# A change to a kernel

A Trainium2 kernel in Tile for eight cores. Each change is traced through the code before it is run; then its result is given, and at the end why.

## The inputs

From the reference program:

~~~python
D_MODEL = 1024
BATCH = 1
SEQ = 512
DEPTH = 1
SB_HEADS = 8
SB_HEAD_DIM = 64
SB_BLOCK = 128
DN_HEADS = 4
DN_KEY_DIM = 128
DN_VALUE_DIM = 128
DN_CONV = 4
DN_CHUNK = 64
D_FF = 2816
N_MOD = 9
EPS = 1e-6
SB_W = SB_HEADS * SB_HEAD_DIM
DN_QK_W = DN_HEADS * DN_KEY_DIM
DN_V_W = DN_HEADS * DN_VALUE_DIM
IN_SPLITS = (SB_W, SB_W, SB_W, DN_QK_W, DN_QK_W, DN_V_W, DN_V_W, DN_HEADS, DN_HEADS, D_MODEL, D_MODEL)
IN_WIDTH = 3 * SB_W + 2 * DN_QK_W + 2 * DN_V_W + 2 * DN_HEADS + 2 * D_MODEL
kernel_name = "hybrid_stickbreak_gdn_macaron_adaln"
_drawn_inputs = setup_float32
def setup_float32(seed: int = 0) -> dict:
    key = jax.random.key(0)
    ks = jax.random.split(key, 24)
    nrm = lambda k, shape, fan_in: jax.random.normal(k, shape, jnp.float32) * (fan_in ** -0.5)
    gain = lambda k, shape: 1.0 + 0.02 * jax.random.normal(k, shape, jnp.float32)
    dt = jnp.exp(jax.random.uniform(ks[14], (DEPTH, DN_HEADS), jnp.float32, np.log(1e-3), np.log(1e-1)))
    return {
        "x": jax.random.normal(ks[0], (BATCH, SEQ, D_MODEL), jnp.float32),
        "c": jax.random.normal(ks[1], (BATCH, D_MODEL), jnp.float32),
        "w_ada": nrm(ks[2], (DEPTH, D_MODEL, N_MOD * D_MODEL), D_MODEL),
        "b_ada": 0.02 * jax.random.normal(ks[3], (DEPTH, N_MOD * D_MODEL), jnp.float32),
        "g_ffn1": gain(ks[4], (DEPTH, D_MODEL)),
        "w_ffn1_in": nrm(ks[5], (DEPTH, D_MODEL, 2 * D_FF), D_MODEL),
        "w_ffn1_out": nrm(ks[6], (DEPTH, D_FF, D_MODEL), D_FF),
        "g_mix": gain(ks[7], (DEPTH, D_MODEL)),
        "w_in": nrm(ks[8], (DEPTH, D_MODEL, IN_WIDTH), D_MODEL),
        "g_q_sb": gain(ks[9], (DEPTH, SB_HEAD_DIM)),
        "g_k_sb": gain(ks[10], (DEPTH, SB_HEAD_DIM)),
        "w_conv": nrm(ks[11], (DEPTH, DN_CONV, 2 * DN_QK_W + DN_V_W), DN_CONV),
        "a_log": jnp.log(jax.random.uniform(ks[12], (DEPTH, DN_HEADS), jnp.float32, 1.0, 16.0)),
        "dt_bias": dt + jnp.log(-jnp.expm1(-dt)),
        "g_dn_out": gain(ks[13], (DEPTH, DN_VALUE_DIM)),
        "w_up_sb": nrm(ks[15], (DEPTH, SB_W, D_MODEL), SB_W),
        "w_up_dn": nrm(ks[16], (DEPTH, DN_V_W, D_MODEL), DN_V_W),
        "w_out": nrm(ks[17], (DEPTH, D_MODEL, D_MODEL), D_MODEL),
        "g_ffn2": gain(ks[18], (DEPTH, D_MODEL)),
        "w_ffn2_in": nrm(ks[19], (DEPTH, D_MODEL, 2 * D_FF), D_MODEL),
        "w_ffn2_out": nrm(ks[20], (DEPTH, D_FF, D_MODEL), D_FF),
    }
def setup_float32(seed=0):
    import zlib
    import numpy as np
    out = dict(_drawn_inputs(seed))
    spreads = {}
    factors = {'g_ffn1': 6.603,
     'g_mix': 5.443,
     'g_q_sb': 32.003,
     'g_k_sb': 32.314,
     'g_dn_out': 24.198,
     'g_ffn2': 21.437}
    for name, (base, spread) in spreads.items():
        noise = np.random.default_rng([zlib.crc32(name.encode()), seed]).standard_normal(out[name].shape)
        drawn = base * np.exp(spread * noise) if base else spread * noise
        out[name] = __import__('jax').numpy.asarray(drawn.astype(out[name].dtype))
    for name, factor in factors.items():
        out[name] = (out[name] * factor).astype(out[name].dtype)
    return out
def setup_inputs():
    return {k: jnp.asarray(v).astype(jnp.bfloat16) for k, v in setup_float32(0).items()}
~~~

## The kernel

This version passes the check below.

~~~python
import numpy as np
import ml_dtypes
import concourse.bass as bass
import concourse.tile as tile
from concourse import mybir
bf = mybir.dt.bfloat16
f32 = mybir.dt.float32
AF = mybir.ActivationFunctionType
ALU = mybir.AluOpType
ACT_E = mybir.EngineType.Activation
SP_E = mybir.EngineType.SP
G8 = [list(range(8))]
EPS = 1e-6
FK = [(0, 128), (128, 128), (256, 96)]
def input_shard_spec():
    ax = ("core_a", "core_b", "hbm")
    return {
        "w_ffn1_out": (None, ax, None),
        "w_ffn2_out": (None, ax, None),
        "w_ada": (None, ax, None),
        "c": (None, ax),
    }
BANKS = dict(
    pma=[0], pmb=[4], tp=[1, 2, 3, 4], rp=[5], pB=[6], rp2=[4], hp=[4], pab=[0, 5, 6, 1], pa=[2], pb=[3],
    po=[0, 5, 6, 1, 2, 3, 0, 5], pr=[6, 1], pq=[4], pf=[4, 2], wps=[5], wpt=[1],
    pba=[1], pk0=[0], pk1=[4], pk2=[5], pqk=[7], pvz=[6], pgb=[2], pgc=[1], pc=[3], pss=[1], pkk=[4],
    pD0=[1], pD1=[4], pP=[2], ptk=[0], pkq=[5], ptv=[3], pqn=[6], pks=[0], prr=[5], pvt=[3],
    zp=[7, 6, 0], lp=[6, 7, 0], pY=[2, 1], pM=[4], pE=[2], pS=[1], pO=[3], pf_=[4], pys=[2],
    pus=[6], pud=[4], pw=[7])
def _consts():
    i = np.arange(128)
    ident = np.eye(128)
    incl = (i[:, None] <= i[None, :]) * 1.0
    ut = (i[:, None] > i[None, :]) * 1.0
    blk = ((i[:, None] // 64) == (i[None, :] // 64)) * 1.0
    sel = np.zeros((128, 128))
    sel[64 + np.arange(64), np.arange(64)] = 1.0
    nmask = np.where(i[:, None] < i[None, :], 0.0, -1e30)
    lv = []
    for b in (1, 2, 4, 8, 16, 32, 64):
        jb, ib = i[:, None] // b, i[None, :] // b
        lv.append(-1.0 * ((jb % 2 == 0) & (ib == jb + 1)))
    arr = np.concatenate([ident, incl, ut, blk, sel, nmask] + lv + [ident] * 4 + [-ident], axis=1)
    return arr.astype(ml_dtypes.bfloat16), incl.astype(np.float32)
def kernel(tc, ins, outs):
    nc = tc.nc
    V, S, P, T = nc.vector, nc.scalar, nc.gpsimd, nc.tensor
    out = outs[0]
    cb_np, cf_np = _consts()
    cb_d = nc.inline_tensor(cb_np, name="cst_b")
    cf_d = nc.inline_tensor(cf_np, name="cst_f")
    with tc.sbuf_pool(name="sb", bufs=1) as pool, tc.psum_pool(name="ps", bufs=1) as pp, \
            tc.manual_schedule(engines={ACT_E, SP_E, mybir.EngineType.PE, mybir.EngineType.DVE}):
        def st(shape, dt, name, tag=None):
            return pool.tile(shape, dt, name=name, tag=tag or name)
        uses = {}
        def ps(shape, dt, name):
            seq = BANKS[name]
            uses[name] = uses.get(name, -1) + 1
            return pp.tile(shape, dt, name=name, tag="b%d" % seq[uses[name] % len(seq)])
        def mm(o, l, r, a, z, skip=False):
            T.matmul(o, lhsT=l, rhs=r, start=a, stop=z, skip_group_check=skip)
        def keep_warm(rhs, n, name="wps"):
            wps = ps([128, 512], f32, name)
            for _ in range(n):
                mm(wps[:, 0:rhs.shape[1]], rhs[:, 0:128], rhs, True, True)
        def after(load, trig):
            tc.add_manual_dep(load.ins, trig.ins.name,
                              mybir.DependencyInfo(mybir.DependencyClass.Sync, mybir.DependencyReason.DATA),
                              reason="load yields the DMA queues to the exchange")
        D = nc.sync.dma_start
        S.preload_act_table_set("natural_log_exp_and_others")
        ccol = st([128, 1], bf, "ccol")
        D(out=ccol[:], in_=ins["c"].rearrange("o p -> p o"))
        wa = st([128, 9216], bf, "wa", "t_wa")
        D(out=wa[:, 0:2048], in_=ins["w_ada"][0][:, 0:2048])
        cb = st([128, cb_np.shape[1]], bf, "cb")
        ident = cb[:, 0:128]
        m_incl, m_ut, m_blk, m_sel, m_neg = (cb[:, 128 * k:128 * k + 128] for k in range(1, 6))
        lvm = [cb[:, 768 + 128 * k:896 + 128 * k] for k in range(7)]
        ident4 = cb[:, 768 + 896:768 + 896 + 512]
        nident = cb[:, 2176:2304]
        xt = st([128, 4, 1024], bf, "xt", "t_xt")
        xsrc = ins["x"][0].rearrange("(b p) d -> p b d", p=128)
        S.dma_start(out=cb[:, 0:128], in_=cb_d[:, 0:128])
        D(out=xt[:, 0], in_=xsrc[:, 0])
        S.dma_start(out=xt[:, 1], in_=xsrc[:, 1])
        D(out=xt[:, 2], in_=xsrc[:, 2])
        S.dma_start(out=xt[:, 3], in_=xsrc[:, 3])
        rows = st([96, 128], bf, "rows")
        rows2 = st([14, 128], bf, "rows2")
        for k, n in enumerate(("g_ffn1", "g_mix", "g_ffn2")):
            D(out=rows[8 * k:8 * k + 8], in_=ins[n][0].rearrange("(k p) -> k p", p=128))
        D(out=rows[24:96], in_=ins["b_ada"][0].rearrange("(k p) -> k p", p=128))
        pid = nc.sync.partition_id()
        h = pid // 2
        par = pid % 2
        oth = (1 - par) * 64
        w1 = st([128, 8, 2, 352], bf, "w1", "t_w")
        w1s = ins["w_ffn1_in"][0].rearrange("(k p) n -> p k n", p=128)
        w1o = st([128, 3, 1024], bf, "w1o", "t_wo")
        nhalf = st([128, 4], f32, "nhalf")
        phalf = st([128, 4], f32, "phalf")
        ones = st([128, 128], bf, "ones")
        onesf = st([128, 128], f32, "onesf")
        epst = st([128, 1], f32, "epst")
        one1 = st([128, 1], f32, "one1")
        epf = st([128, 1], f32, "epf")
        V.memset(ones[:], 1.0)
        V.memset(epst[:], EPS)
        V.memset(one1[:], 1.0)
        V.memset(onesf[:], 1.0)
        P.memset(phalf[:], 0.5)
        P.memset(epf[:], 16.0 * 128.0 * EPS * EPS)
        zeros = st([128, 512], bf, "zeros")
        P.memset(zeros[:], 0.0)
        cs = st([128, 4], f32, "cs")
        chl = st([128, 2], bf, "chl")
        S.activation(cs[:, 0:1], ccol[:], AF.Exp, scale=-1.0)
        V.tensor_scalar(cs[:, 1:2], cs[:, 0:1], 1.0, None, op0=ALU.add)
        V.reciprocal(cs[:, 2:3], cs[:, 1:2])
        V.tensor_tensor(cs[:, 3:4], cs[:, 2:3], ccol[:], op=ALU.mult)
        V.tensor_copy(chl[:, 0:1], cs[:, 3:4])
        V.tensor_tensor(chl[:, 1:2], cs[:, 3:4], chl[:, 0:1], op=ALU.subtract)
        def ada(b0, b1, name):
            nb = b1 - b0
            pm = ps([128, nb, 2], f32, "pm" + name)
            for b in range(nb):
                mm(pm[:, b], wa[:, 128 * (b0 + b):128 * (b0 + b) + 128], chl[:], True, True)
            mine = st([128, nb], f32, "mm" + name)
            V.tensor_reduce(mine[:], pm[:], axis=mybir.AxisListType.X, op=ALU.add)
            every = st([128, 8, nb], f32, "me" + name)
            with tc.collective(replica_groups=G8, shared_outs=[every[:]], sems=1) as cc:
                inc = cc.remote_dma_broadcast_einops(every[:], mine[:], remote_sem=cc.sems[0],
                                                     repeat="R p f -> S p R f")
                cc.wait_inc(cc.sems[0], inc, acquire=[every[:]])
                trig = cc.last_trigger
            return every, trig
        def ada_sum(every, nb, name):
            red = st([128, nb], f32, "mr" + name)
            V.tensor_reduce(red[:], every[:].rearrange("p r b -> p b r"), axis=mybir.AxisListType.X, op=ALU.add)
            return red
        ev0, trig_a = ada(0, 16, "a")
        for q in range(4):
            for ab in (0, 1):
                dl = D(out=w1[:, 2 * q:2 * q + 2, ab],
                       in_=w1s[:, 2 * q:2 * q + 2, bass.ds(pid * 352 + 2816 * ab, 352)])
                if q == 0 and ab == 0:
                    after(dl, trig_a)
        D(out=wa[:, 2048:9216], in_=ins["w_ada"][0][:, 2048:9216])
        D(out=cb[:, 128:], in_=cb_d[:, 128:])
        cvs = ins["w_conv"][0]
        D(out=rows2[0:4], in_=cvs[:, bass.ds(h * 128 + 512, 128)])
        D(out=rows2[4:8], in_=cvs[:, bass.ds(h * 128, 128)])
        D(out=rows2[8:12, 0:64], in_=cvs[:, bass.ds(h * 128 + oth + 1024, 64)])
        D(out=rows2[8:12, 64:128], in_=cvs[:, bass.ds(pid * 64 + 1024, 64)])
        D(out=rows2[12:13, 0:64], in_=ins["g_q_sb"][:, :])
        D(out=rows2[12:13, 64:128], in_=ins["g_k_sb"][:, :])
        D(out=rows2[13:14, 0:64], in_=ins["g_dn_out"][0:1, bass.ds(oth, 64)])
        D(out=rows2[13:14, 64:128], in_=ins["g_dn_out"][0:1, bass.ds(par * 64, 64)])
        xo = st([64, 1024], bf, "xo")
        D(out=xo[:], in_=ins["x"][0][bass.ds(pid * 64, 64), :])
        D(out=w1o[:, 0:2], in_=ins["w_ffn1_out"][0][0:256].rearrange("(k p) n -> p k n", p=128))
        D(out=w1o[0:96, 2], in_=ins["w_ffn1_out"][0][256:352])
        cf = st([128, 128], f32, "cf")
        D(out=cf[:], in_=cf_d[:, :])
        al = st([128, 2], bf, "al")
        D(out=al[:, 0:1], in_=ins["a_log"][0:1, bass.ds(h, 1)].partition_broadcast(128))
        D(out=al[:, 1:2], in_=ins["dt_bias"][0:1, bass.ds(h, 1)].partition_broadcast(128))
        wsrc = ins["w_in"][0].rearrange("(k p) n -> p k n", p=128)
        wkq = st([128, 8, 3, 128], bf, "wkq")
        wvz = st([128, 8, 128], bf, "wvz")
        wba = st([128, 8, 2], bf, "wba")
        wqk = st([128, 8, 128], bf, "wqk")
        wr = st([128, 8, 2, 128], bf, "wr")
        D(out=wba[:, :, 0:1], in_=wsrc[:, :, bass.ds(h + 3584, 1)])
        D(out=wba[:, :, 1:2], in_=wsrc[:, :, bass.ds(h + 3588, 1)])
        D(out=wkq[:, :, 0], in_=wsrc[:, :, bass.ds(h * 128 + 2048, 128)])
        D(out=wkq[:, :, 1], in_=wsrc[:, :, bass.ds(h * 128 + 1536, 128)])
        D(out=wkq[:, :, 2, 0:64], in_=wsrc[:, :, bass.ds(h * 128 + oth + 2560, 64)])
        D(out=wkq[:, :, 2, 64:128], in_=wsrc[:, :, bass.ds(pid * 64 + 2560, 64)])
        D(out=wvz[:, :, 0:64], in_=wsrc[:, :, bass.ds(pid * 64 + 1024, 64)])
        D(out=wvz[:, :, 64:128], in_=wsrc[:, :, bass.ds(pid * 64 + 3072, 64)])
        D(out=wqk[:, :, 0:64], in_=wsrc[:, :, bass.ds(pid * 64, 64)])
        D(out=wqk[:, :, 64:128], in_=wsrc[:, :, bass.ds(pid * 64 + 512, 64)])
        ss = st([128, 8], f32, "ss")
        V.memset(ss[:], 0.0)
        junk = st([128, 2, 1024], bf, "junk", "t_part0")
        rx = st([128, 4], f32, "rx")
        rB = st([128, 512], f32, "rB")
        def sqv(b, o, n, col):
            V.scalar_tensor_tensor(junk[:, 1, o:o + n], xt[:, b, o:o + n], 1.0, xt[:, b, o:o + n],
                                   op0=ALU.mult, op1=ALU.mult, accum_out=ss[:, col:col + 1])
        def gains(red, b0, jsh, jsc, gofs, name):
            g = st([128, 8], f32, "g" + name)
            t = st([128, 16], f32, "gt_" + name)
            V.tensor_tensor(t[:, 0:8], red[:, 8 * jsc - b0:8 * jsc - b0 + 8], vecs[:, 24 + 8 * jsc:32 + 8 * jsc], op=ALU.add)
            V.scalar_tensor_tensor(g[:], t[:, 0:8], 1.0, vecs[:, gofs:gofs + 8], op0=ALU.add, op1=ALU.mult)
            V.tensor_tensor(t[:, 8:16], red[:, 8 * jsh - b0:8 * jsh - b0 + 8], vecs[:, 24 + 8 * jsh:32 + 8 * jsh], op=ALU.add)
            return g, t[:, 8:16]
        S.activation(junk[:, 0], xt[:, 0], AF.Square, accum_out=ss[:, 0:1])
        sqv(1, 0, 1024, 1)
        sqv(3, 0, 1024, 3)
        S.activation(junk[:, 0, 0:512], xt[:, 2, 0:512], AF.Square, accum_out=ss[:, 2:3])
        sqv(2, 512, 512, 4)
        V.tensor_tensor(ss[:, 2:3], ss[:, 2:3], ss[:, 4:5], op=ALU.add)
        rp = ps([128, 128], bf, "rp")
        tps = []
        for j in range(4):
            tp = ps([128, 2, 512], bf, "tp")
            tps.append(tp)
        for b in (1, 0, 3, 2):
            for k in range(8):
                T.transpose(tps[k // 2][:, k % 2, 128 * b:128 * b + 128], xt[:, b, 128 * k:128 * k + 128], ident)
            if b == 3:
                T.transpose(rp[:, 0:96], rows[0:96, :], ident[0:96, 0:96])
        vecs = st([128, 128], f32, "vecs")
        V.tensor_copy(vecs[:, 0:96], rp[:, 0:96])
        S.activation(rx[:], ss[:, 0:4], AF.Ln, scale=1.0 / 1024, bias=epst[:])
        S.activation(rx[:], rx[:], AF.Exp, scale=-0.5)
        rxh = st([128, 2, 4], bf, "rxh")
        V.tensor_copy(rxh[:, 0], rx[:])
        V.tensor_tensor(rxh[:, 1], rx[:], rxh[:, 0], op=ALU.subtract)
        dgx = st([128, 2, 4, 128], bf, "dgx", "t_ggb")
        for i in (0, 1):
            V.tensor_tensor(dgx[:, i], ident.unsqueeze(1).to_broadcast([128, 4, 128]),
                            rxh[:, i].unsqueeze(2).to_broadcast([128, 4, 128]), op=ALU.mult)
        r0 = ada_sum(ev0, 16, "a")
        g1, s1 = gains(r0, 0, 0, 1, 0, "1")
        keep_warm(xt[:, 2, 0:512], 2)
        pB = ps([128, 512], f32, "pB")
        for i in (0, 1):
            mm(pB[:], ones[:], dgx[:, i].rearrange("p b t -> p (b t)"), i == 0, i == 1)
        S.copy(rB[:, 0:256], pB[:, 0:256])
        V.tensor_copy(rB[:, 256:512], pB[:, 256:512])
        u1 = st([128, 8, 512], bf, "u1", "t_u1")
        u1f = st([128, 2, 512], f32, "u1f", "t_part1")
        for k in range(8):
            V.scalar_tensor_tensor(u1f[:, k % 2], tps[k // 2][:, k % 2], g1[:, k:k + 1], rB[:], op0=ALU.mult, op1=ALU.mult)
            S.activation(u1[:, k], u1f[:, k % 2], AF.Identity, bias=s1[:, k:k + 1])
        S.preload_act_table_set("silu_and_others")
        def ffn(uk, win, wout, name, mid=None, gate=None):
            hid = st([128, 3, 512], bf, "hid" + name, "t_hid")
            sil = st([128, 3, 512], f32, "sil" + name, "t_sil")
            def act(m, w, pa, pb):
                S.activation(sil[0:w, m], pa[0:w], AF.Silu)
                V.tensor_tensor(hid[0:w, m], sil[0:w, m], pb[0:w], op=ALU.mult)
            acc = [ps([128, 512], f32, "pab") for _ in range(4)]
            for k in range(8):
                for i in range(4):
                    mm(acc[i][:], win[:, k, i % 2, 128 * (i // 2):128 * (i // 2) + 128], uk(k), k == 0, k == 7)
            act(0, 128, acc[0], acc[1])
            act(1, 128, acc[2], acc[3])
            pa = ps([128, 512], f32, "pa")
            pb = ps([128, 512], f32, "pb")
            for k in range(8):
                mm(pa[0:96], win[:, k, 0, 256:352], uk(k), k == 0, k == 7)
            for k in range(8):
                mm(pb[0:96], win[:, k, 1, 256:352], uk(k), k == 0, k == 7)
            act(2, 96, pa, pb)
            S.preload_act_table_set("natural_log_exp_and_others")
            parts = [st([128, 8, 4, 64], bf, "part%d%s" % (i, name), "t_part%d" % i) for i in (0, 1)]
            recvs = [st([128, 8, 4, 64], bf, "recv%d%s" % (i, name), "t_recv%d" % i) for i in (0, 1)]
            for grp in ((0, 1, 2, 3), (4, 5, 6, 7)):
                i = grp[0] // 4
                pos = [ps([128, 512], f32, "po") for _ in grp]
                for n in grp:
                    for k in (0, 1):
                        mm(pos[n % 4][:], wout[:, k, 128 * n:128 * n + 128], hid[:, k], k == 0, False)
                for n in grp:
                    mm(pos[n % 4][:], wout[0:96, 2, 128 * n:128 * n + 128], hid[0:96, 2], False, True)
                    src = pos[n % 4][:].rearrange("p (s t) -> p s t", s=8)
                    if n % 2 and gate is not None:
                        V.tensor_scalar(parts[i][:, :, n % 4], src, gate[:, n:n + 1], None, op0=ALU.mult)
                    elif n % 2:
                        V.tensor_copy(parts[i][:, :, n % 4], src)
                    else:
                        S.activation(parts[i][:, :, n % 4], src, AF.Copy,
                                     scale=1.0 if gate is None else gate[:, n:n + 1])
                if i == 0 and mid is not None:
                    mid()
            trigs = []
            with tc.collective(replica_groups=G8, shared_outs=[r[:] for r in recvs], sems=2) as cc:
                for i in (0, 1):
                    inc = cc.remote_dma_broadcast_einops(
                        recvs[i][:].rearrange("p r n t -> p r (n t)"), parts[i][:].rearrange("p r n t -> p r (n t)"),
                        remote_sem=cc.sems[i], rearrange="R p S f -> S p R f")
                    cc.wait_inc(cc.sems[i], inc, acquire=[recvs[i][:]])
                    trigs.append(cc.last_trigger)
            return recvs, trigs
        def bcn(ap, n=4):
            return ap.unsqueeze(2).to_broadcast([128, n, 64])
        def rsum(i, recvs, gate, hprev, hn):
            pr = ps([128, 4, 64], f32, "pr")
            for r in range(8):
                mm(pr[:], ident, recvs[i][:, r], r == 0, r == 7)
            if gate is None:
                V.tensor_tensor(hn[:, 4 * i:4 * i + 4], pr[:], hprev[:, 4 * i:4 * i + 4], op=ALU.add)
                return
            t = st([128, 4, 64], f32, "rt" + hn.name, "t_rt%d" % i)
            V.tensor_tensor(t[:], pr[:], bcn(gate[:, 4 * i:4 * i + 4]), op=ALU.mult)
            V.tensor_tensor(hn[:, 4 * i:4 * i + 4], t[:], hprev[:, 4 * i:4 * i + 4], op=ALU.add)
        def norm_gather(hn, g, s, name, produce):
            sq = st([128, 8, 64], bf, "sq" + name, "t_sq")
            hg = st([128, 8, 64], f32, "hg" + name, "t_hg")
            pq = ps([128, 64], f32, "pq")
            for i in (0, 1):
                produce(i)
                sl = slice(4 * i, 4 * i + 4)
                S.activation(sq[:, sl], hn[:, sl], AF.Square)
                P.tensor_tensor(hg[:, sl], hn[:, sl], bcn(g[:, sl]), op=ALU.mult)
            for k in range(8):
                mm(pq[:], ones[:], sq[:, k], k == 0, k == 7)
            keep_warm(sq[:].rearrange("p n t -> p (n t)"), 7)
            rb = st([128, 64], f32, "rb" + name, "t_rb")
            S.activation(rb[:], pq[:], AF.Ln, scale=1.0 / 1024, bias=epst[:])
            S.activation(rb[:], rb[:], AF.Exp, scale=-0.5)
            un = [st([128, 4, 64], bf, "un%d%s" % (i, name), "t_un%d" % i) for i in (0, 1)]
            ug = [st([128, 8, 4, 64], bf, "ug%d%s" % (i, name), "t_ug%d" % i) for i in (0, 1)]
            for i in (0, 1):
                sl = slice(4 * i, 4 * i + 4)
                V.tensor_tensor(hg[:, sl], hg[:, sl], rb[:].unsqueeze(1).to_broadcast([128, 4, 64]), op=ALU.mult)
                V.tensor_tensor(un[i][:], hg[:, sl], bcn(s[:, sl]), op=ALU.add)
            keep_warm(un[1][:].rearrange("p n t -> p (n t)"), 8)
            trig = None
            with tc.collective(replica_groups=G8, shared_outs=[ug[0][:], ug[1][:]], sems=2) as cc:
                for i in (0, 1):
                    inc = cc.remote_dma_broadcast_einops(
                        ug[i][:].rearrange("p r n t -> p r (n t)"), un[i][:].rearrange("p n t -> p (n t)"),
                        remote_sem=cc.sems[i], repeat="R p f -> S p R f")
                    cc.wait_inc(cc.sems[i], inc, acquire=[ug[i][:]])
                    trig = cc.last_trigger
            return (lambda k: ug[k // 4][:, :, k % 4]), ug, trig
        h0 = st([128, 8, 64], f32, "h0")
        md = {}
        def mid1():
            md["ev"] = ada(16, 72, "b")[0]
            rp2 = ps([128, 128], bf, "rp2")
            T.transpose(rp2[:, 0:14], rows2[0:14, :], ident[0:14, 0:14])
            V.tensor_copy(vecs[:, 96:110], rp2[:, 0:14])
            hp = ps([128, 8, 64], bf, "hp")
            for k in range(8):
                T.transpose(hp[:, k], xo[:, 128 * k:128 * k + 128], ident[0:64, 0:64])
            V.tensor_copy(h0[:], hp[:])
        rc1, trg1 = ffn(lambda k: u1[:, k], w1, w1o, "1", mid=mid1)
        r1 = ada_sum(md["ev"], 56, "b")
        for nm, j, sc in (("gt1", 2, 0.5), ("gt2", 5, 0.5), ("gt3", 8, 0.5)):
            g = st([128, 8], f32, nm)
            V.tensor_tensor(g[:], r1[:, 8 * j - 16:8 * j - 8], vecs[:, 24 + 8 * j:32 + 8 * j], op=ALU.add)
            V.tensor_scalar(g[:], g[:], sc, None, op0=ALU.mult)
            md[nm] = g
        md["2"] = gains(r1, 16, 3, 4, 8, "2")
        md["3"] = gains(r1, 16, 6, 7, 16, "3")
        gt1, gt2, gt3 = md["gt1"], md["gt2"], md["gt3"]
        dg = st([128, 12, 128], bf, "dg")
        for k in range(12):
            P.tensor_scalar(dg[:, k], ident, vecs[:, 96 + k:97 + k], None, op0=ALU.mult)
        gqk = st([128, 1], f32, "gqk")
        V.tensor_copy(gqk[:], vecs[:, 108:109])
        V.tensor_scalar(gqk[0:64], vecs[0:64, 108:109], 0.125, None, op0=ALU.mult)
        gdn = st([128, 1], f32, "gdn")
        V.tensor_scalar(gdn[:], vecs[:, 109:110], 0.5, None, op0=ALU.mult)
        pads = []
        for i in range(3):
            pd = st([128, 515], bf, "pad%d" % i)
            P.memset(pd[:, 0:3], 0.0)
            pads.append(pd)
        Pz = st([128, 6, 4, 128], bf, "Pz")
        P.memset(Pz[:], 0.0)
        nea = st([128, 2], f32, "nea")
        V.tensor_copy(nea[:, 1:2], al[:, 1:2])
        S.activation(nea[:, 0:1], al[:, 0:1], AF.Exp)
        V.tensor_scalar(nea[:, 0:1], nea[:, 0:1], -1.0, None, op0=ALU.mult)
        h1 = st([128, 8, 64], f32, "h1")
        def prod1(i):
            rsum(i, rc1, gt1, h0, h1)
            if i == 0:
                keep_warm(rc1[0][:].rearrange("p r n t -> p (r n t)")[:, 0:512], 3)
        u2, ug2, trg2 = norm_gather(h1, md["2"][0], md["2"][1], "u2", prod1)
        dl = D(out=wr[:, :, 0], in_=wsrc[:, :, bass.ds(pid * 128 + 3592, 128)])
        after(dl, trg2)
        D(out=wr[:, :, 1], in_=wsrc[:, :, bass.ds(pid * 128 + 4616, 128)])
        wup = st([128, 8, 1024], bf, "wup", "t_wa")
        D(out=wup[0:64], in_=ins["w_up_sb"][0].rearrange("(r p) n -> p r n", p=64))
        D(out=wup[64:128], in_=ins["w_up_dn"][0].rearrange("(r p) n -> p r n", p=64))
        wo = st([128, 8, 1024], bf, "wo", "t_wout")
        D(out=wo[:], in_=ins["w_out"][0].rearrange("(k p) n -> p k n", p=128))
        w2 = st([128, 8, 2, 352], bf, "w2", "t_w")
        w2s = ins["w_ffn2_in"][0].rearrange("(k p) n -> p k n", p=128)
        w2o = st([128, 3, 1024], bf, "w2o", "t_wo")
        for ab in (0, 1):
            D(out=w2[:, :, ab], in_=w2s[:, :, bass.ds(pid * 352 + 2816 * ab, 352)])
        D(out=w2o[:, 0:2], in_=ins["w_ffn2_out"][0][0:256].rearrange("(k p) n -> p k n", p=128))
        D(out=w2o[0:96, 2], in_=ins["w_ffn2_out"][0][256:352])
        def p3(t):
            return t.rearrange("p (r t) -> p r t", r=8)
        def c4(t):
            return t.rearrange("p (c t) -> p c t", c=4)
        def bc(a):
            return a.unsqueeze(2).to_broadcast([128, 4, 128])
        def stream(p, w):
            for k in range(8):
                mm(p3(p[:]), w[:, k], u2(k), k == 0, k == 7)
                yield
        def draw(it, n):
            for _ in range(n):
                next(it, None)
        kqv = st([128, 3, 512], bf, "kqv")
        kqs = st([128, 2, 512], bf, "kqs")
        pba = ps([128, 4, 2], f32, "pba")
        pkqv = [ps([128, 512], f32, "pk%d" % i) for i in range(3)]
        pvz = ps([128, 512], f32, "pvz")
        pqk = ps([128, 512], f32, "pqk")
        sk, sq_, sv = (stream(pkqv[i], wkq[:, :, i]) for i in range(3))
        svz = stream(pvz, wvz)
        sqk = stream(pqk, wqk)
        def ba_half(half):
            for tb in range(4):
                for q in (0, 1):
                    for k in range(4 * half, 4 * half + 4):
                        mm(pba[64 * q:64 * q + 64, tb], ug2[half][:, 2 * tb + q, k % 4], wba[:, k], False, k == 7, True)
        mm(pba[:].rearrange("p a b -> p (a b)"), zeros[:, 0:128], zeros[:, 0:8], True, False, True)
        ba_half(0)
        draw(sk, 4)
        draw(sq_, 4)
        ba_half(1)
        draw(sk, 4)
        draw(sq_, 4)
        aa = st([128, 4], f32, "aa")
        ab_ = st([128, 4], f32, "ab_")
        beta = st([128, 4], f32, "beta")
        gg = st([128, 4], f32, "gg")
        ggb = st([128, 4, 128], f32, "ggb", "t_ggb")
        V.tensor_scalar(aa[:], pba[:, :, 1], nea[:, 1:2], None, op0=ALU.add)
        S.activation(ab_[:], aa[:], AF.Abs)
        S.activation(ab_[:], ab_[:], AF.Exp, scale=-1.0)
        S.activation(ab_[:], ab_[:], AF.Ln, bias=one1[:])
        S.activation(beta[:], pba[:, :, 0], AF.Exp, scale=-1.0)
        S.preload_act_table_set("exp_and_others")
        V.scalar_tensor_tensor(gg[:], aa[:], 0.0, ab_[:], op0=ALU.max, op1=ALU.add)
        V.tensor_scalar(gg[:], gg[:], nea[:, 0:1], None, op0=ALU.mult)
        V.tensor_copy(ggb[:], bc(gg[:]))
        V.tensor_copy(pads[0][:, 3:515], pkqv[0][:])
        V.tensor_scalar(beta[:], beta[:], 1.0, None, op0=ALU.add)
        V.reciprocal(beta[:], beta[:])
        pgc = ps([128, 4], f32, "pgc")
        mm(pgc[:], cf[:], gg[:], True, True)
        pgb = ps([128, 4, 128], f32, "pgb")
        for c in range(4):
            mm(pgb[:, c], ggb[:, c], cf[:], True, True)
        gc = st([128, 4], f32, "gc")
        egc = st([128, 4], f32, "egc")
        da = st([128, 4, 128], f32, "da")
        mx = st([128, 4096], bf, "mx", "t_xt")
        E_ = c4(mx[:, 0:512])
        ETS = c4(mx[:, 512:1024])
        LT = c4(mx[:, 1024:1536])
        AT = c4(mx[:, 1536:2048])
        RH = mx[:, 2048:3072].rearrange("p (c a t) -> p c a t", c=4, a=2)
        Y = mx[:, 3072:4096].rearrange("p (c a t) -> p c a t", c=4, a=2)
        egB = st([128, 4, 128], bf, "egB")
        egl = st([128, 4], f32, "egl")
        V.tensor_copy(gc[:], pgc[:])
        for c in range(4):
            V.tensor_scalar(da[:, c], pgb[:, c], gc[:, c:c + 1], 0.0, op0=ALU.subtract, op1=ALU.min)
        S.copy(pads[1][:, 3:515], pkqv[1][:])
        def conv_mm(i):
            pc = ps([128, 512], f32, "pc")
            def go():
                for j in range(4):
                    mm(pc[:], dg[:, 4 * i + j], pads[i][:, j:j + 512], j == 0, j == 3)
                    yield
            return pc, go()
        def conv_post(i, pc):
            th_ = st([128, 512], f32, "thc%d" % i, "t_thc%d" % (i % 2))
            S.activation(th_[:], pc[:], AF.Tanh, scale=0.5)
            return lambda: V.scalar_tensor_tensor(kqv[:, i], th_[:], 1.0, pc[:], op0=ALU.add, op1=ALU.mult)
        pc0, cv0 = conv_mm(0)
        draw(cv0, 4)
        draw(sv, 4)
        draw(svz, 4)
        S.activation(E_, da[:], AF.Exp)
        P.tensor_tensor(ETS, E_, m_incl.unsqueeze(1).to_broadcast([128, 4, 128]), op=ALU.mult)
        conv_post(0, pc0)()
        V.tensor_tensor(kqs[:, 0], kqv[:, 0], kqv[:, 0], op=ALU.mult)
        S.activation(egc[:], gc[:], AF.Exp)
        S.activation(egB[:], pgb[:], AF.Exp)
        S.activation(egl[:], pgb[:, :, 127], AF.Exp)
        pkk = ps([128, 4, 128], f32, "pkk")
        for c in range(4):
            kc = kqv[:, 0, 128 * c:128 * c + 128]
            mm(pkk[:, c], kc, kc, True, True)
        draw(svz, 1)
        pss = ps([128, 4], f32, "pss")
        for c in range(4):
            mm(pss[:, c:c + 1], kqs[:, 0, 128 * c:128 * c + 128], ones[:, 0:1], True, True)
        sse = st([128, 4], f32, "sse")
        V.tensor_scalar(sse[:], pss[:], 4.0 * EPS, None, op0=ALU.add)
        Sj = st([128, 4], f32, "Sj")
        V.reciprocal(Sj[:], sse[:])
        V.tensor_tensor(Sj[:], Sj[:], beta[:], op=ALU.mult)
        for c in range(4):
            V.scalar_tensor_tensor(LT[:, c], pkk[:, c], Sj[:, c:c + 1], ETS[:, c], op0=ALU.mult, op1=ALU.mult)
        Nl = st([128, 7, 4, 128], bf, "Nl", "t_u1")
        for l in range(7):
            (P if l else V).tensor_tensor(Nl[:, l], LT, lvm[l].unsqueeze(1).to_broadcast([128, 4, 128]), op=ALU.mult)
        nk = st([128, 4], f32, "nk")
        P.tensor_tensor(nk[:], sse[:], phalf[:], op=ALU.pow)
        kdf = st([128, 4], f32, "kdf")
        V.tensor_tensor(kdf[:], ETS[:, :, 127], Sj[:], op=ALU.mult)
        pc1, cv1 = conv_mm(1)
        draw(cv1, 4)
        sttq = conv_post(1, pc1)
        ptk = ps([128, 4, 128], bf, "ptk")
        for c in range(4):
            T.transpose(ptk[:, c], kqv[:, 0, 128 * c:128 * c + 128], ident)
        Kd = st([128, 4, 128], bf, "Kd")
        def rhk(c):
            S.activation(RH[:, c, 1], ptk[:, c], AF.Copy, scale=egc[:, c:c + 1])
            S.activation(Kd[:, c], ptk[:, c], AF.Copy, scale=kdf[:, c:c + 1])
        rhk(0)
        draw(sv, 2)
        pD = []
        Dsb = []
        for g in (0, 1):
            d = ps([128, 2, 2, 128], f32, "pD%d" % g)
            mm(d[:].rearrange("p a c t -> p (a c t)"), ident, ident4, True, False, True)
            pD.append(d)
        for g in (0, 1):
            for c in (0, 1):
                mm(pD[g][:, 0, c], Nl[:, 0, 2 * g + c], ident, False, False, True)
                mm(pD[g][:, 1, c], ident, Nl[:, 0, 2 * g + c], False, False, True)
            dsb = st([128, 2, 2, 128], bf, "Dsb%d" % g)
            Dsb.append(dsb)
        V.tensor_copy(Dsb[0][:], pD[0][:])
        S.copy(Dsb[1][:], pD[1][:])
        draw(sv, 2)
        S.copy(pads[2][:, 3:515], pkqv[2][:])
        sttq()
        def halves(ap, l, e):
            return ap.rearrange("p (j e b) -> p j e b", e=2, b=1 << l)[:, :, e]
        def halves2(ap, l, e):
            return ap.rearrange("p c (j e b) -> p c j e b", e=2, b=1 << l)[:, :, :, e]
        pPt = ps([128, 2, 2, 64], f32, "pP")
        def lv_p(g, l):
            for c in (0, 1):
                mm(pPt[:, g, c].rearrange("p (j b) -> p j b", b=1 << l), Nl[:, l, 2 * g + c],
                   halves(Dsb[g][:, 0, c], l, 0), True, True, True)
        def lv_z(g, l):
            V.tensor_copy(halves2(Pz[:, l - 1, 2 * g:2 * g + 2], l, 0),
                          pPt[:, g].rearrange("p c (j b) -> p c j b", b=1 << l))
        def lv_u(g, l):
            pz = Pz[:, l - 1, 2 * g:2 * g + 2]
            for c in (0, 1):
                if l < 6:
                    mm(halves(pD[g][:, 0, c], l, 0), Dsb[g][:, 1, c], halves(pz[:, c], l, 0), False, False, True)
                mm(halves(pD[g][:, 1, c], l, 1), pz[:, c], halves(Dsb[g][:, 1, c], l, 1), False, l == 6, True)
        def lv_c(g, l):
            for a in ((0, 1) if l < 6 else (1,)):
                V.tensor_copy(halves2(Dsb[g][:, a], l, a), halves2(pD[g][:, a], l, a))
        def level(l, fills=()):
            f = list(fills) + [None] * 4
            def fill(i):
                if f[i] is not None:
                    f[i]()
            lv_z(0, l)
            fill(0)
            lv_u(0, l)
            if l > 1:
                lv_c(1, l - 1)
            fill(1)
            lv_p(1, l)
            lv_c(0, l)
            fill(2)
            if l < 6:
                lv_p(0, l + 1)
            lv_z(1, l)
            fill(3)
            lv_u(1, l)
            if l == 6:
                lv_c(1, 6)
        def D_(*its):
            def go():
                for it, n in its:
                    draw(it, n)
            return go
        lv_p(0, 1)
        level(1, [D_((svz, 1)), D_((svz, 2)), lambda: (draw(sqk, 2), sttq()), D_((sqk, 1))])
        for c in range(1, 4):
            rhk(c)
        gz = st([128, 512], f32, "gz")
        S.activation(gz[64:128], pvz[64:128], AF.Tanh, scale=0.5)
        pc2, cv2 = conv_mm(2)
        level(2, [D_((cv2, 1)), D_((cv2, 1)), D_((cv2, 2)), D_((sqk, 1))])
        sttv = conv_post(2, pc2)
        S.preload_act_table_set("natural_log_exp_and_others")
        QgT = st([128, 512], bf, "QgT")
        P.tensor_tensor(QgT[:], kqv[:, 1], egB[:].rearrange("p c t -> p (c t)"), op=ALU.mult)
        def gz_stt():
            V.scalar_tensor_tensor(gz[64:128], gz[64:128], 1.0, pvz[64:128], op0=ALU.add, op1=ALU.mult)
        level(3, [D_((sqk, 2)), D_((sqk, 2)), gz_stt])
        qks = st([128, 512], bf, "qks")
        S.activation(qks[:], pqk[:], AF.Square)
        vT = st([64, 512], bf, "vT")
        S.copy(vT[:], pvz[0:64])
        pkq = ps([128, 4, 128], f32, "pkq")
        def kq_mm():
            for c in range(4):
                mm(pkq[:, c], kqv[:, 0, 128 * c:128 * c + 128], kqv[:, 1, 128 * c:128 * c + 128], True, True)
        def at(*cs):
            for c in cs:
                V.scalar_tensor_tensor(AT[:, c], pkq[:, c], Sj[:, c:c + 1], ETS[:, c], op0=ALU.mult, op1=ALU.mult)
        pqn = ps([128, 512], f32, "pqn")
        rqk = st([128, 512], f32, "rqk", "t_ggb")
        def qn_mm():
            mm(pqn[:], m_blk, qks[:], True, True)
            S.activation(rqk[:], pqn[:], AF.Ln, scale=1.0 / 64, bias=epst[:])
            S.activation(rqk[:], rqk[:], AF.Exp, scale=-0.5)
        level(4, [kq_mm, lambda: (qn_mm(), at(0, 1)), lambda: at(2, 3)])
        S.activation(kqs[:, 1], kqv[:, 1], AF.Square, scale=float(np.sqrt(4.0 * 16384.0 * EPS)))
        prr = ps([128, 512], f32, "prr")
        sr0 = stream(prr, wr[:, :, 0])
        ptv = ps([128, 4, 128], bf, "ptv")
        qkn = st([128, 512], bf, "qkn")
        def tv_mm():
            for c in range(4):
                T.transpose(ptv[:, c], kqv[:, 2, 128 * c:128 * c + 128], ident)
        pks = ps([64, 512], f32, "pks")
        kn = st([64, 512], bf, "kn")
        def ks_mm():
            mm(pks[:], m_sel[:, 0:64], qkn[:], True, True)
            S.copy(kn[:], pks[:])
        level(5, [D_((sr0, 1)),
                  lambda: (draw(sr0, 1), V.scalar_tensor_tensor(qkn[:], pqk[:], gqk[:, 0:1], rqk[:], op0=ALU.mult, op1=ALU.mult)),
                  lambda: (draw(sr0, 1), ks_mm()), lambda: (draw(sr0, 1), sttv())])
        banks = [[(3, 0), (1, 128)], [(2, 0)], [(0, 0)]]
        sbt = {}
        sbn = {}
        sbl = {}
        def sb_scores(bi):
            w = sum(512 - 128 * b for b, _ in banks[bi])
            zp = ps([128, w], f32, "zp")
            for b, o in banks[bi]:
                wb = 512 - 128 * b
                mm(zp[:, o:o + wb], kn[:, 128 * b:128 * b + 128], qkn[0:64, 128 * b:512], True, False, True)
                mm(zp[:, o:o + 128], ident, m_neg, False, True, True)
            ls = st([128, w], f32, "ls%d" % bi, "t_ls%d" % bi)
            rp_ = st([128, w], f32, "rp%d" % bi, "t_rp%d" % bi)
            sp_ = st([128, w], bf, "sp%d" % bi)
            nl_ = st([128, w], bf, "nl%d" % bi)
            S.activation(ls[:], zp[:], AF.Abs)
            S.activation(ls[:], ls[:], AF.Exp, scale=-1.0)
            S.activation(ls[:], ls[:], AF.Ln, bias=one1[:])
            S.activation(rp_[:], zp[:], AF.Relu)
            if bi < 2:
                P.tensor_tensor(sp_[:], rp_[:], ls[:], op=ALU.add)
            wt_ = st([128, w], bf, "wT%d" % bi)
            for b, o in banks[bi]:
                sbt[b] = (sp_, nl_, wt_, o)
            sbn[bi] = (sp_, nl_, zp, ls, rp_, wt_)
        def sb_nl(bi):
            sp_, nl_, zp, ls, rp_, _ = sbn[bi]
            if bi == 2:
                V.tensor_tensor(sp_[:], rp_[:], ls[:], op=ALU.add)
            V.scalar_tensor_tensor(nl_[:], zp[:], 0.0, ls[:], op0=ALU.min, op1=ALU.subtract)
        def sb_weights_mm(bi):
            w = sum(512 - 128 * b for b, _ in banks[bi])
            lp = ps([128, w], f32, "lp")
            for b, o in banks[bi]:
                wb = 512 - 128 * b
                sp_, nl_, wt_, _ = sbt[b]
                mm(lp[:, o:o + wb], nident, nl_[:, o:o + wb], True, False, True)
                mm(lp[:, o:o + wb], m_ut, sp_[:, o:o + wb], False, b == 3, True)
                for b2 in range(b + 1, 4):
                    s2_, _, _, o2 = sbt[b2]
                    mm(lp[:, o + 128 * (b2 - b):o + wb], ones[:], s2_[:, o2:o2 + 512 - 128 * b2], False, b2 == 3, True)
            sbl[bi] = lp
        def sb_weights_exp(bi):
            S.activation(sbn[bi][5][:], sbl[bi][:], AF.Exp, scale=-1.0)
        level(6, [lambda: (tv_mm(), sb_scores(0)), None, lambda: sb_scores(1), D_((sr0, 1))])
        for c in range(4):
            S.activation(RH[:, c, 0], ptv[:, c], AF.Copy, scale=nk[:, c:c + 1])
        draw(sr0, 3)
        rs = st([128, 8, 2, 64], bf, "rs", "t_recv1")
        pYs = []
        for g in (0, 1):
            pY = ps([128, 2, 2, 128], f32, "pY")
            for c in (0, 1):
                mm(pY[:, c].rearrange("p a d -> p (a d)"), Dsb[g][:, 1, c],
                   RH[:, 2 * g + c].rearrange("p a d -> p (a d)"), True, True)
            pYs.append(pY)
        sb_scores(2)
        pM = ps([128, 2, 128], f32, "pM")
        MT = st([128, 2, 128], bf, "MT")
        Sts = [None]
        def y_copy(g, a):
            V.tensor_copy(Y[:, 2 * g:2 * g + 2, a], pYs[g][:, :, a])
        def mt(c):
            mm(pM[:, c - 1], Y[:, c, 1], Kd[:, c], True, True)
            V.scalar_tensor_tensor(MT[:, c - 1], ident, egl[:, c:c + 1], pM[:, c - 1], op0=ALU.mult, op1=ALU.subtract)
        def state(c):
            pS = ps([128, 128], f32, "pS")
            mm(pS[:], Kd[:, c], Y[:, c, 0], True, c == 0)
            if c:
                mm(pS[:], MT[:, c - 1], Sts[c][:], False, True)
            stt = st([128, 128], bf, "St%d" % (c + 1))
            V.tensor_copy(stt[:], pS[:])
            Sts.append(stt)
        y_copy(0, 1)
        y_copy(0, 0)
        y_copy(1, 1)
        y_copy(1, 0)
        mt(1)
        state(0)
        mt(2)
        pE = ps([128, 3, 128], f32, "pE")
        for c in range(3):
            mm(pE[:, c], Y[:, c + 1, 1], AT[:, c + 1], True, True)
        pvt = ps([128, 4, 64], bf, "pvt")
        for c in range(4):
            T.transpose(pvt[:, c], vT[:, 128 * c:128 * c + 128], ident[0:64, 0:64])
        state(1)
        QeT = st([128, 3, 128], bf, "QeT")
        V.tensor_tensor(QeT[:], QgT[:, 128:512].rearrange("p (c t) -> p c t", c=3), pE[:], op=ALU.subtract)
        vsb = st([128, 4, 64], bf, "vsb")
        V.tensor_copy(vsb[:], pvt[:])
        state(2)
        pO = ps([128, 4, 128], f32, "pO")
        for c in range(4):
            mm(pO[:, c], Y[:, c, 0], AT[:, c], True, c == 0)
            if c:
                mm(pO[:, c], Sts[c][:], QeT[:, c - 1], False, True)
        sb_nl(0)
        sb_nl(1)
        S.copy(rs[:, :, 0], p3(prr[:]))
        prr = ps([128, 512], f32, "prr")
        sr1 = stream(prr, wr[:, :, 1])
        draw(sr1, 4)
        sb_weights_mm(1)
        draw(sr1, 4)
        pOf = pO[:].rearrange("p c t -> p (c t)")
        sb_nl(2)
        sqo = st([128, 512], bf, "sqo")
        S.activation(sqo[:], pOf, AF.Square)
        V.scalar_tensor_tensor(gz[64:128], gz[64:128], gdn[64:128], pOf[64:128], op0=ALU.mult, op1=ALU.mult)
        sb_weights_exp(1)
        sb_weights_mm(0)
        sb_weights_exp(0)
        keep_warm(QgT[:], 2, "wpt")
        pf_ = ps([128, 512], f32, "pf_")
        mm(pf_[:], ones[:], kqs[:, 1], True, False)
        mm(pf_[:], ones[:], sqo[:], False, True)
        ff = st([128, 512], f32, "ff", "t_ls0")
        S.activation(ff[64:128], pf_[64:128], AF.Ln, scale=1.0 / 128, bias=epf[64:128])
        S.activation(ff[64:128], ff[64:128], AF.Exp, scale=-0.5)
        keep_warm(QgT[:], 3, "wpt")
        sb_weights_mm(2)
        sb_weights_exp(2)
        yT = st([128, 512], bf, "yT")
        V.tensor_tensor(yT[64:128], gz[64:128], ff[64:128], op=ALU.mult)
        S.preload_act_table_set("silu_and_others")
        keep_warm(QgT[:], 3, "wpt")
        pys = ps([64, 512], f32, "pys")
        for b in range(4):
            wb = 512 - 128 * b
            _, _, wt_, o = sbt[b]
            mm(pys[:, 128 * b:512], vsb[:, b], wt_[:, o:o + wb], b == 0, b == 3, True)
        V.tensor_copy(yT[0:64], pys[:])
        V.tensor_copy(rs[:, :, 1], p3(prr[:]))
        rrv = st([128, 8, 2, 64], bf, "rrv", "t_recv0")
        yr = st([128, 8, 64], bf, "yr")
        with tc.collective(replica_groups=G8, shared_outs=[rrv[:], yr[:]], sems=2) as cc:
            inc = cc.remote_dma_broadcast_einops(
                rrv[:].rearrange("p r n t -> p r (n t)"), rs[:].rearrange("p r n t -> p r (n t)"),
                remote_sem=cc.sems[0], rearrange="R p S f -> S p R f")
            cc.wait_inc(cc.sems[0], inc, acquire=[rrv[:]])
            inc = cc.remote_dma_broadcast_einops(
                yr[:], yT[:].rearrange("p (s t) -> p s t", s=8),
                remote_sem=cc.sems[1], rearrange="R p S f -> S p R f")
            cc.wait_inc(cc.sems[1], inc, acquire=[yr[:]])
        keep_warm(yT[:], 4, "wpt")
        th = st([128, 8, 2, 64], f32, "th", "t_sil")
        S.activation(th[:], rrv[:], AF.Tanh, scale=0.5)
        S.preload_act_table_set("natural_log_exp_and_others")
        m1 = st([128, 8, 64], f32, "m1", "t_part0")
        m2 = st([128, 8, 64], f32, "m2", "t_part1")
        mg = st([128, 8, 64], bf, "mg")
        pus = ps([128, 8, 64], f32, "pus")
        pud = ps([128, 8, 64], f32, "pud")
        pw = ps([128, 8, 64], f32, "pw")
        mm(pw[:].rearrange("p n t -> p (n t)"), zeros[:, 0:128], zeros[:], True, False, True)
        for i in (0, 1):
            sl = slice(4 * i, 4 * i + 4)
            for n in range(4 * i, 4 * i + 4):
                for r in range(8):
                    mm(pus[:, n], wup[0:64, r, 128 * n:128 * n + 128], yr[0:64, r], r == 0, r == 7, True)
            V.scalar_tensor_tensor(m1[:, sl], th[:, sl, 0], 1.0, pus[:, sl], op0=ALU.add, op1=ALU.mult)
            for n in range(4 * i, 4 * i + 4):
                for r in range(8):
                    mm(pud[:, n], wup[64:128, r, 128 * n:128 * n + 128], yr[64:128, r], r == 0, r == 7, True)
            V.scalar_tensor_tensor(m2[:, sl], th[:, sl, 1], 1.0, pud[:, sl], op0=ALU.add, op1=ALU.mult)
            V.tensor_tensor(mg[:, sl], m1[:, sl], m2[:, sl], op=ALU.add)
        for i in (0, 1):
            for n in range(8):
                for k in range(4 * i, 4 * i + 4):
                    mm(pw[:, n], wo[:, k, 128 * n:128 * n + 128], mg[:, k], False, k == 7, True)
        h2 = st([128, 8, 64], f32, "h2")
        h2t = st([128, 8, 64], f32, "h2t", "da")
        def prod2(i):
            sl = slice(4 * i, 4 * i + 4)
            V.tensor_tensor(h2t[:, sl], pw[:, sl], bcn(gt2[:, sl]), op=ALU.mult)
            V.tensor_tensor(h2[:, sl], h2t[:, sl], h1[:, sl], op=ALU.add)
        u3, _, _ = norm_gather(h2, md["3"][0], md["3"][1], "u3", prod2)
        S.preload_act_table_set("silu_and_others")
        rc2, _ = ffn(u3, w2, w2o, "2", gate=gt3)
        h3 = st([128, 8, 64], bf, "h3")
        fa = st([64, 2, 8, 512], bf, "fa", "t_wout")
        fos = []
        for i in (0, 1):
            rsum(i, rc2, None, h2, h3)
            pf = ps([64, 4, 128], bf, "pf")
            for n in range(4):
                T.transpose(pf[:, n], h3[:, 4 * i + n], ident)
            fo = st([64, 512], bf, "fo%d" % i)
            S.copy(fo[:], pf[:].rearrange("p n d -> p (n d)"))
            fos.append(fo)
        with tc.collective(replica_groups=G8, shared_outs=[fa[:]], sems=2) as cc:
            for i in (0, 1):
                inc = cc.remote_dma_broadcast_einops(fa[:, i], fos[i][:], remote_sem=cc.sems[i],
                                                     repeat="R p f -> S p R f")
                cc.wait_inc(cc.sems[i], inc, acquire=[fa[:, i]])
        osrc = out[0].rearrange("(r p) d -> p r d", p=64)
        for i in (0, 1):
            D(out=osrc[:, :, 512 * i:512 * i + 512], in_=fa[:, i])
~~~

## The check

Each version is built for the chip and then run in the instruction-level simulator with its race detector on. The run must end, and the outputs must be finite and agree with the reference within bounds. A version can fail by a data race, a semaphore race, a deadlock, NaN or inf, wrong values, a read of memory that it has not written, or a refusal by the build. The simulator fills memory that was never written with NaN and refuses most reads of bytes that still belong to an earlier tile. Tile gives a tile its slot at its first write; tiles of one tag take their slots in the order in which the code first writes them, while other ready work may be reordered; a deadlock over slots is found when the kernel is built.

## Change 1, to the kernel above

~~~diff
--- before.py
+++ after.py
@@ -24,7 +24,7 @@
     pma=[0], pmb=[4], tp=[1, 2, 3, 4], rp=[5], pB=[6], rp2=[4], hp=[4], pab=[0, 5, 6, 1], pa=[2], pb=[3],
     po=[0, 5, 6, 1, 2, 3, 0, 5], pr=[6, 1], pq=[4], pf=[4, 2], wps=[5], wpt=[1],
     pba=[1], pk0=[0], pk1=[4], pk2=[5], pqk=[7], pvz=[6], pgb=[2], pgc=[1], pc=[3], pss=[1], pkk=[4],
-    pD0=[1], pD1=[4], pP=[2], ptk=[0], pkq=[5], ptv=[3], pqn=[6], pks=[0], prr=[5], pvt=[3],
+    pD0=[1], pD1=[4], pP=[2], ptk=[0], pkq=[5], ptv=[3], pqn=[0], pks=[0], prr=[5], pvt=[3],
     zp=[7, 6, 0], lp=[6, 7, 0], pY=[2, 1], pM=[4], pE=[2], pS=[1], pO=[3], pf_=[4], pys=[2],
     pus=[6], pud=[4], pw=[7])
 def _consts():
@@ -598,7 +598,7 @@
         P.tensor_tensor(QgT[:], kqv[:, 1], egB[:].rearrange("p c t -> p (c t)"), op=ALU.mult)
         def gz_stt():
             V.scalar_tensor_tensor(gz[64:128], gz[64:128], 1.0, pvz[64:128], op0=ALU.add, op1=ALU.mult)
-        level(3, [D_((sqk, 2)), D_((sqk, 2)), gz_stt])
+        level(3, [D_((sqk, 2)), D_((sqk, 2)), sttv])
         qks = st([128, 512], bf, "qks")
         S.activation(qks[:], pqk[:], AF.Square)
         vT = st([64, 512], bf, "vT")
@@ -616,23 +616,21 @@
             mm(pqn[:], m_blk, qks[:], True, True)
             S.activation(rqk[:], pqn[:], AF.Ln, scale=1.0 / 64, bias=epst[:])
             S.activation(rqk[:], rqk[:], AF.Exp, scale=-0.5)
-        level(4, [kq_mm, lambda: (qn_mm(), at(0, 1)), lambda: at(2, 3)])
-        S.activation(kqs[:, 1], kqv[:, 1], AF.Square, scale=float(np.sqrt(4.0 * 16384.0 * EPS)))
-        prr = ps([128, 512], f32, "prr")
-        sr0 = stream(prr, wr[:, :, 0])
         ptv = ps([128, 4, 128], bf, "ptv")
-        qkn = st([128, 512], bf, "qkn")
         def tv_mm():
             for c in range(4):
                 T.transpose(ptv[:, c], kqv[:, 2, 128 * c:128 * c + 128], ident)
+        level(4, [kq_mm, lambda: (qn_mm(), at(0, 1)), lambda: (tv_mm(), at(2, 3))])
+        for c in range(4):
+            S.activation(RH[:, c, 0], ptv[:, c], AF.Copy, scale=nk[:, c:c + 1])
+        prr = ps([128, 512], f32, "prr")
+        sr0 = stream(prr, wr[:, :, 0])
+        qkn = st([128, 512], bf, "qkn")
         pks = ps([64, 512], f32, "pks")
         kn = st([64, 512], bf, "kn")
         def ks_mm():
             mm(pks[:], m_sel[:, 0:64], qkn[:], True, True)
             S.copy(kn[:], pks[:])
-        level(5, [D_((sr0, 1)),
-                  lambda: (draw(sr0, 1), V.scalar_tensor_tensor(qkn[:], pqk[:], gqk[:, 0:1], rqk[:], op0=ALU.mult, op1=ALU.mult)),
-                  lambda: (draw(sr0, 1), ks_mm()), lambda: (draw(sr0, 1), sttv())])
         banks = [[(3, 0), (1, 128)], [(2, 0)], [(0, 0)]]
         sbt = {}
         sbn = {}
@@ -677,10 +675,13 @@
             sbl[bi] = lp
         def sb_weights_exp(bi):
             S.activation(sbn[bi][5][:], sbl[bi][:], AF.Exp, scale=-1.0)
-        level(6, [lambda: (tv_mm(), sb_scores(0)), None, lambda: sb_scores(1), D_((sr0, 1))])
-        for c in range(4):
-            S.activation(RH[:, c, 0], ptv[:, c], AF.Copy, scale=nk[:, c:c + 1])
-        draw(sr0, 3)
+        level(5, [D_((sr0, 1)),
+                  lambda: (draw(sr0, 1), V.scalar_tensor_tensor(qkn[:], pqk[:], gqk[:, 0:1], rqk[:], op0=ALU.mult, op1=ALU.mult)),
+                  lambda: (draw(sr0, 1), ks_mm()), D_((sr0, 1))])
+        sb_scores(0)
+        level(6, [D_((sr0, 1)), lambda: (draw(sr0, 1), gz_stt()), None, D_((sr0, 1))])
+        sb_scores(1)
+        draw(sr0, 1)
         rs = st([128, 8, 2, 64], bf, "rs", "t_recv1")
         pYs = []
         for g in (0, 1):
@@ -689,7 +690,11 @@
                 mm(pY[:, c].rearrange("p a d -> p (a d)"), Dsb[g][:, 1, c],
                    RH[:, 2 * g + c].rearrange("p a d -> p (a d)"), True, True)
             pYs.append(pY)
+        draw(sr0, 8)
+        S.copy(rs[:, :, 0], p3(prr[:]))
         sb_scores(2)
+        prr = ps([128, 512], f32, "prr")
+        sr1 = stream(prr, wr[:, :, 1])
         pM = ps([128, 2, 128], f32, "pM")
         MT = st([128, 2, 128], bf, "MT")
         Sts = [None]
@@ -719,27 +724,28 @@
         pvt = ps([128, 4, 64], bf, "pvt")
         for c in range(4):
             T.transpose(pvt[:, c], vT[:, 128 * c:128 * c + 128], ident[0:64, 0:64])
+        draw(sr1, 2)
         state(1)
+        draw(sr1, 2)
         QeT = st([128, 3, 128], bf, "QeT")
         V.tensor_tensor(QeT[:], QgT[:, 128:512].rearrange("p (c t) -> p c t", c=3), pE[:], op=ALU.subtract)
         vsb = st([128, 4, 64], bf, "vsb")
         V.tensor_copy(vsb[:], pvt[:])
+        sb_nl(0)
         state(2)
+        sb_nl(1)
+        draw(sr1, 2)
+        draw(sr1, 8)
+        S.copy(rs[:, :, 1], p3(prr[:]))
         pO = ps([128, 4, 128], f32, "pO")
         for c in range(4):
             mm(pO[:, c], Y[:, c, 0], AT[:, c], True, c == 0)
             if c:
                 mm(pO[:, c], Sts[c][:], QeT[:, c - 1], False, True)
-        sb_nl(0)
-        sb_nl(1)
-        S.copy(rs[:, :, 0], p3(prr[:]))
-        prr = ps([128, 512], f32, "prr")
-        sr1 = stream(prr, wr[:, :, 1])
-        draw(sr1, 4)
         sb_weights_mm(1)
-        draw(sr1, 4)
         pOf = pO[:].rearrange("p c t -> p (c t)")
         sb_nl(2)
+        S.activation(kqs[:, 1], kqv[:, 1], AF.Square, scale=float(np.sqrt(4.0 * 16384.0 * EPS)))
         sqo = st([128, 512], bf, "sqo")
         S.activation(sqo[:], pOf, AF.Square)
         V.scalar_tensor_tensor(gz[64:128], gz[64:128], gdn[64:128], pOf[64:128], op0=ALU.mult, op1=ALU.mult)
@@ -766,7 +772,6 @@
             _, _, wt_, o = sbt[b]
             mm(pys[:, 128 * b:512], vsb[:, b], wt_[:, o:o + wb], b == 0, b == 3, True)
         V.tensor_copy(yT[0:64], pys[:])
-        V.tensor_copy(rs[:, :, 1], p3(prr[:]))
         rrv = st([128, 8, 2, 64], bf, "rrv", "t_recv0")
         yr = st([128, 8, 64], bf, "yr")
         with tc.collective(replica_groups=G8, shared_outs=[rrv[:], yr[:]], sems=2) as cc:
~~~

### Trace

1. The hunks in order.
- BANKS: `pqn` goes from bank 6 to bank 0.
- `level(3, ...)`: fill 2 becomes `sttv` (reads `pc2` in bank 3, writes `kqv[:, 2]`) in place of `gz_stt` (reads `pvz` in bank 6).
- Around level 4: `ptv` (bank 3) and `tv_mm` move ahead of it, and `tv_mm` runs in fill 2. The `RH[:, c, 0]` copies follow it. The `kqs[:, 1]` Square and the old `level(5)` call leave.
- Around levels 5 and 6: both calls come after the `sb_` helpers. `sb_scores(0)` stands between them, `gz_stt` is in fill 1 of level 6, and `sb_scores(1)` follows level 6.
- After the `pY` loop: `draw(sr0, 8)`, the `rs[:, :, 0]` copy, then the second `prr` after `sb_scores(2)`.
- State section: `sr1` is drawn in pieces, `sb_nl(0)` and `sb_nl(1)` come earlier, and `rs[:, :, 1]` is copied by ACT.
- Tail: the Square comes after `sb_nl(2)`, and the DVE copy of `rs[:, :, 1]` is removed.

2. The method for banks. Each tag `b0` to `b7` has one slot, since the PSUM pool has `bufs=1`. PE, ACT and DVE follow written order under `manual_schedule`. A tile whose first write precedes, in written order, the last access of the earlier tile in its bank would close a cycle if that access depends on the write or on work written behind it. Each bank touched is therefore walked as a list of last accesses and first writes.

3. Bank 0 holds `pk0`, `ptk`, `pqn`, `pks`, `zp` (third use), `lp` (third use). Is `ptk` still read when `pqn` is first written? `rhk(0)` ran before the `pD` loop, and `for c in range(1, 4): rhk(c)` runs after level 1. `qn_mm` writes `pqn` in level 4, fill 1. The only read of `pqn` is the Ln inside `qn_mm`; `ks_mm` writes `pks` in level 5, fill 2, and `S.copy(kn[:], pks[:])` frees it. `sb_scores(2)` then takes bank 0 after level 6. `sb_nl(2)` reads that `zp` last, ahead of `sb_weights_mm(2)`, the third `lp`. The order holds.

4. Bank 6 holds `pvz`, `zp` (second use), `lp` (first use). Moving `gz_stt` later lengthens the life of `pvz`, so does a writer of bank 6 come before it? `pqn` was that writer, and it has moved to bank 0. The `vT` copy after level 3 reads `pvz[0:64]`, and `gz_stt` reads rows 64:128 in fill 1 of level 6. The next user is the second `zp`, in `sb_scores(1)`, which is now written after `level(6, ...)`. The first `lp` call is `sb_weights_mm(1)`, and `sb_nl(1)` stands above it after `state(2)`. The chain closes.

5. Bank 7 holds `pqk`, `zp` (first use), `lp` (second use). The last read of `pqk` is the `qkn` instruction in level 5, fill 1. `sb_scores(0)` follows all of level 5. It also needs `qkn` and `kn`, written in fills 1 and 2 of that level, so its operands exist. `sb_nl(0)` reads this `zp` before `sb_weights_mm(0)`. No cycle.

6. Bank 3 holds `pc0`, `pc1`, `pc2`, `ptv`, `pvt`, `pO`. Is `pc2` complete when `sttv` runs? Level 2 draws `cv2` 1, 1 and 2 times, four in all, which is its whole range. `sttv = conv_post(2, pc2)` then issues the Tanh before level 3. In level 3, fill 2, `sttv` reads `th_` and `pc2` and writes all of `kqv[:, 2]`. The transposes in level 4, fill 2, read those bytes and take bank 3 after that last read of `pc2`. The four `RH[:, c, 0]` copies free `ptv`, `pvt` is written after `pE`, and `V.tensor_copy(vsb[:], pvt[:])` precedes `pO`. The later position of `draw(sr1, ...)` touches none of these.

7. Does the old level-5 `sttv` survive as a second call on a released bank? The new level 5 ends in `D_((sr0, 1))`, so it runs once. The repeated `sttq` in level 1 is untouched and precedes `conv_mm(2)`.

8. Bank 5 holds `pk2`, `pkq`, `prr`, second `prr`, `wps`. `at(0, 1)` and `at(2, 3)` finish reading `pkq` in level 4. `sr0` starts in level 5, fill 0. Trips for `sr0`: level 5 draws 1, 1, 1, 1; level 6 draws 1 in fill 0, 1 in fill 1, none in fill 2, 1 in fill 3, for seven; `draw(sr0, 1)` makes eight, with k = 7 stopping the group. `draw(sr0, 8)` is then empty because `next(it, None)` tolerates an exhausted generator. The `rs[:, :, 0]` copy is therefore of a finished sum.

9. Which tile does `prr` name at each copy? The first `S.copy` precedes the rebinding, and the stream keeps its own `p`. The second stream draws 2, 2, 2, then the remaining 2 of `draw(sr1, 8)`: eight matmuls. Its first write comes after the ACT copy that frees the slot. ACT then copies `rs[:, :, 1]`, before the collective sends `rs`. Both halves are written, so no unwritten bytes are sent. The `wps` users come later still.

10. Banks 1, 2 and 4. `sb_scores(0)` between levels falls amid open accumulations in `pD0` and `pD1`. The Trainium skill states that a `first_mm` matmul clears bits in its own bank only; `zp` is in bank 7, `prr` in 5 and `pks` in 0, so the partial sums in 1 and 4 keep their bits. `pPt` in bank 2 holds `lv_p(0, 6)` from level 5 until `lv_z(0, 6)`; nothing in between writes bank 2. `pY` and `pM` still follow level 6.

11. `nk` feeds `RH[:, c, 0]` earlier than before. It is written by `P.tensor_tensor(nk[:], sse[:], phalf[:], op=ALU.pow)` from `sse`, well before level 1, and depends on nothing later. Tile adds the cross-engine wait. `RH` stays unread until `pY`.

12. Does the moved Square still precede its reader? `kqs[:, 1]` is written after `sb_nl(2)`, and `mm(pf_[:], ones[:], kqs[:, 1], True, False)` comes later. `kqv[:, 1]` is not rewritten after level 1. The loaded table set is `natural_log_exp_and_others`, which already served Square for `qks` after level 3 and still serves `sqo`. Legal.

13. SBUF tags. `rs` takes `t_recv1` after the last read in `prod1`. `ff` takes `t_ls0` after `sb_nl(0)`, which only moved earlier. `sb_nl(0)` and `sb_nl(1)` read `zp` and `ls` from `sb_scores`, which run before them; `sp_` comes from GpSimd with SBUF inputs only, as it must. No tile is added, so no space is needed. Names: `tv_mm`, `ptv`, `qkn`, `ks_mm` and `sb_scores` are all bound before their calls.

14. Cross-engine cycle over `sr1`: PE waits on the ACT copy of `rs[:, :, 0]`; ACT reaches it after the activations of `sb_scores(1)`, which need PE work written earlier. Every dependency points backward in written order. The two GpSimd sums for `sp_` need only earlier ACT results.

15. Weighing: no fault was found. The riskiest access is `gz_stt` reading `pvz` as late as level 6, closed by `pqn=[0]` together with `sb_scores(1)` standing after `level(6, ...)`. The forecast is a pass, with a small remainder for the dense reordering.

Verdict before the run: it passes the check (chance of passing: 92 in 100).

### Result

The version passed the check.

## Why change 1 passed

A near version deadlocked:

~~~text
concourse.bass_interp.DeadlockException: Deadlock detected!
Tile pqn_947 (needed by I-961, InstMatmult from kernel.py::62) is waiting for a slot of tag 'b6' of pool 'ps' (bufs=1); all of that tag's slots are held by pvz_646.
If the tiles on a line above must be live at the same time, raise bufs= for their tag or give some of them another tag.
Core 0, ins I-962, InstActivation from kernel.py::617 deadlocked waiting for instruction I-961, InstMatmult from kernel.py::62 to complete in instruction I-962
Core 0, ins I-963, InstActivation from kernel.py::618 deadlocked waiting for instruction I-962, InstActivation from kernel.py::617 to complete in instruction I-963
[cut]
~~~

From that version to this one:

~~~diff
--- before.py
+++ after.py
@@ -25,5 +25,5 @@
     po=[0, 5, 6, 1, 2, 3, 0, 5], pr=[6, 1], pq=[4], pf=[4, 2], wps=[5], wpt=[1],
     pba=[1], pk0=[0], pk1=[4], pk2=[5], pqk=[7], pvz=[6], pgb=[2], pgc=[1], pc=[3], pss=[1], pkk=[4],
-    pD0=[1], pD1=[4], pP=[2], ptk=[0], pkq=[5], ptv=[3], pqn=[6], pks=[0], prr=[5], pvt=[3],
+    pD0=[1], pD1=[4], pP=[2], ptk=[0], pkq=[5], ptv=[3], pqn=[0], pks=[0], prr=[5], pvt=[3],
     zp=[7, 6, 0], lp=[6, 7, 0], pY=[2, 1], pM=[4], pE=[2], pS=[1], pO=[3], pf_=[4], pys=[2],
     pus=[6], pud=[4], pw=[7])
@@ -691,4 +691,5 @@
                    RH[:, 2 * g + c].rearrange("p a d -> p (a d)"), True, True)
             pYs.append(pY)
+        draw(sr0, 8)
         S.copy(rs[:, :, 0], p3(prr[:]))
         sb_scores(2)
@@ -735,4 +736,5 @@
         sb_nl(1)
         draw(sr1, 2)
+        draw(sr1, 8)
         S.copy(rs[:, :, 1], p3(prr[:]))
         pO = ps([128, 4, 128], f32, "pO")
~~~

The weakest place is bank 6. The change moves `gz_stt`, which reads `pvz[64:128]`, from level 3 to fill 1 of level 6, so `pvz` keeps the only slot of tag `b6` until then. What keeps this right is `pqn=[0]`: `qn_mm` in level 4 takes bank 0, whose earlier tile `ptk` was last read by the `rhk` copies written after level 1. The next user of bank 6 is the second `zp`, in `sb_scores(1)`, now written after `level(6, ...)`.

The near version kept `pqn=[6]`. Its message names the pair: `pqn_947`, needed by the matmul I-961, waits for tag `b6`, held by `pvz_646`. PE and DVE both issue in written order under `manual_schedule`. PE stops at `qn_mm` in level 4, while the DVE read in level 6 stands behind DVE copies that need PE matmuls written after `qn_mm`, so the slot is never freed. The rule comes from the code (`bufs=1`, one tag per bank) and the message.

The near version also lacked both `draw(..., 8)` lines. Without them `sr0` still reaches eight matmuls, but `sr1` stops at 2 + 2 + 2 = 6 of 8 before its copy, so `rs[:, :, 1]` would be copied from an unfinished sum; this was not run separately, since the deadlock came first.

On a chip. No chip run of this version is shown, and a pass in the simulator leaves that open.

The trace in hindsight. The forecast was right. Steps 3 and 4 decided it: bank 0 is free when `pqn` is first written, and bank 6 has no writer between `pvz` and the second `zp`. The near version's message confirms the pair that step 4 names. Step 8's seven draws plus one, and step 9's 2 + 2 + 2 plus 2, recount correctly.

Step 11 holds: the `nk` line precedes level 1 and its operands come earlier. GpSimd is outside the `manual_schedule` set, so that written place fixes no time; the order rests on Tile's wait, which the step does name. Step 6 is wrong in one word: it speaks of the "later position" of `draw(sr1, ...)`, but the change moves those draws earlier, from after `pO` to before it. Its conclusion stands, since they write bank 5 and not bank 3. Step 12's claim about the table set rests on Square being in that set, whose list is not printed in full.

To carry over. When a read of a PSUM tile is moved later in a manually ordered kernel with one slot per bank, check every tile of that bank first written between the old and new places of the read; and when stream draws are redistributed, count them up to the copy.
